# A change to a kernel

A Trainium2 kernel in raw Bass. Each change is traced through the code before it is run; then its result is given, and at the end why.

## The inputs

From the reference program:

~~~python
D_MODEL = 2048
BATCH = 1
SEQ = 256
DEPTH = 2
HEAD_DIM = 64
DIFF_HEADS = 8
DIFF_QK = 2 * DIFF_HEADS * HEAD_DIM
DIFF_V_DIM = 2 * HEAD_DIM
DIFF_V = DIFF_HEADS * DIFF_V_DIM
Q_BLOCK = 128
SWA_Q_HEADS = 16
SWA_KV_HEADS = 2
SWA_GROUP = SWA_Q_HEADS // SWA_KV_HEADS
SWA_WINDOW = 128
SWA_BLOCK = 128
SWA_Q = SWA_Q_HEADS * HEAD_DIM
SWA_KV = SWA_KV_HEADS * HEAD_DIM
EVEN_SPLITS = [DIFF_QK, DIFF_QK, DIFF_V, SWA_Q, SWA_KV, SWA_KV]
EVEN_IN = sum(EVEN_SPLITS)
MIX_WIDTH = DIFF_V + SWA_Q
LRU_WIDTH = D_MODEL
LRU_BLOCKS = 8
LRU_BLOCK_DIM = LRU_WIDTH // LRU_BLOCKS
CONV_WIDTH = 4
LRU_C = 8.0
D_FF = 4 * D_MODEL
N_EVEN = (DEPTH + 1) // 2
N_ODD = DEPTH // 2
EPS = 1e-6
DEPTH_2 = 1
ATTN_WIDTH = D_MODEL // 2
SSM_WIDTH = D_MODEL - ATTN_WIDTH
HEAD_DIM_2 = 128
N_HEADS = ATTN_WIDTH // HEAD_DIM_2
ROT_DIM = HEAD_DIM_2 // 4
ROPE_THETA = 500000.0
DILATED_PATTERNS = ((128, 1), (512, 4), (2048, 16))
ATT_BLOCK = 128
SSM_GROUP = 16
SSM_STATE = 64
DT_MIN = 1e-3
def setup_inputs(seed=0):
    out = dict(first_inputs(seed))
    for name, value in second_inputs(seed + 1).items():
        if name != "x":
            out[name + "_2"] = value
    return out
def setup_inputs(seed=0):
    import zlib
    import numpy as np
    out = dict(_drawn_inputs(seed))
    spreads = {}
    factors = {'even_sinks': 3.428,
     'odd_gate_b': 8.0,
     'norm1_g_2': 8.0,
     'a_re_2': 64.0,
     'a_im_2': 57.04,
     'log_dt_2': 64.0,
     'b_re_2': 64.0,
     'b_im_2': 64.0,
     'c_re_2': 64.0,
     'c_im_2': 64.0,
     'b_glu_2': 28.19,
     'norm2_g_2': 7.657,
     'final_g_2': 7.766}
    for name, (base, spread) in spreads.items():
        noise = np.random.default_rng([zlib.crc32(name.encode()), seed]).standard_normal(out[name].shape)
        drawn = base * np.exp(spread * noise) if base else spread * noise
        out[name] = __import__('jax').numpy.asarray(drawn.astype(out[name].dtype))
    for name, factor in factors.items():
        out[name] = (out[name] * factor).astype(out[name].dtype)
    return out
~~~

## The kernel

This version passes the check below. Parts that the changes do not touch are left out, as marked.

~~~python
from collections import namedtuple
from contextlib import ExitStack, contextmanager
import math
import numpy as np
import concourse.bass as bass
from concourse import mybir
F32 = mybir.dt.float32
F32R = mybir.dt.float32r
U16 = mybir.dt.uint16
ALU = mybir.AluOpType
ACT = mybir.ActivationFunctionType
AX_X = mybir.AxisListType.X
P = 128
SEQ = 256
M = SEQ // P
D = 2048
KT = D // P
CH = 512
# ... lines 19 to 21 left out
RAW_SLOTS, RING, AHEAD = 6, 5, 3
# ... lines 23 to 38 left out
SEMAPHORES = {
# ... lines 40 to 48 left out
    "raw0": "a unit is loaded into slot 0 of the ring (16 a DMA)",
# ... lines 50 to 60 left out
    "first_hi": "vector: the hi part of x's first two tiles is written",
    "hi_ready": "scalar: the hi part of a unit is written",
    "lo_ready": "vector: the lo part of a unit is written, its slot of the ring is free",
    "unit_used": "tensor: the products with a unit are done, its hi and lo slots are free",
# ... lines 65 to 70 left out
    "turned": "tensor: a staged chunk, or a part of x, is turned in PSUM",
    "split_hi": "scalar: the hi part of turned features is written",
    "split_done": "vector: their lo part too (or scalar: they are copied), the turned PSUM is free",
    "parted": "vector: the upper and the lower two bytes of a staged chunk stand apart in tmp",
# ... lines 75 to 108 left out
    "o_hi": "scalar: their hi part",
    "o_lo": "vector: their lo part",
    "w_hi": "scalar: the hi part of two tiles of the window attention",
    "w_lo": "vector: the lo part",
# ... lines 113 to 116 left out
    "gated": "gpsimd: input gate times xc of a part",
    "gate_free": "scalar: a gate of a part is out of PSUM",
    "lru_exp": "scalar: a and tanh(log a) of a part",
# ... lines 120 to 122 left out
    "lru_driven": "vector: sqrt(1 - a^2) times the gated input of a part",
    "lru_scanned": "vector: the scan of a part",
# ... lines 125 to 157 left out
    "y_square": "scalar: the square of a part of y",
    "y_scaled": "vector: the argument of its gelu's tanh",
    "y_tanh": "scalar: the tanh",
    "y_gelu": "vector: twice gelu of a part of y",
    "y_hi": "scalar: the hi part of two tiles of it",
    "y_lo": "vector: the lo part",
    "gate_ready": "scalar: the tanh of the glu's gate, of two tiles",
    "z_ready": "vector: four times the gate times gelu(y)",
    "z_hi": "scalar: the hi part of two tiles of that",
    "z_lo": "vector: the lo part",
# ... lines 168 to 175 left out
    "d_hi": "scalar: its hi part",
    "d_lo": "vector: its lo part, the bank is free",
# ... lines 178 to 185 left out
Pending = namedtuple("Pending", "kind ps to width")
# ... lines 187 to 199 left out
        before = dict(self.n)
# ... lines 201 to 207 left out
def build(nc, i, out):
# ... lines 209 to 219 left out
    with ExitStack() as ctx:
# ... lines 221 to 224 left out
        raw = at("raw", 0, [RAW_SLOTS, UNIT])
# ... lines 226 to 271 left out
        turned_bytes = [at(f"turned_bytes{j}", 112 + 4 * j, [4 * M, 2 * P], U16) for j in range(4)]
# ... lines 273 to 307 left out
        HEADS = ([("window", pr, m) for pr in range(8) for m in range(M)]
# ... lines 309 to 317 left out
        ROOTED, NORMED = {76: (0, 0, 6), 84: (1, 6, 8)}, {77: (0, 0, 6), 85: (1, 6, 8)}
# ... lines 319 to 324 left out
        def head_pair(p):
            kind, pr, _ = HEADS[2 * p]
# ... lines 327 to 334 left out
        class Program:
            BANKS = ((turn_ps[:].rearrange("p (a two) s -> p a (two s)", two=2), pair[0][:]), (pair[1][:], misc_ps[:]))
            TURNED = ("copy", "relu2", "gelu", "rope", "up", "kv")
            BY = {"kv": "psum_free_act", "copy": "psum_free_act", "relu2": "psum_free_act", "gelu": "psum_free_act",
                  "rope": "psum_free_act", "tokens": "psum_free_act", "silu": "psum_free_act",
                  "sum": "psum_free_dve", "first": "psum_free_dve", "up": "psum_free_dve", "add": "psum_free_dve", "set": "psum_free_dve", "into": "psum_free_dve"}
            STAGED = {"kv": "psum_free_act", "copy": "psum_free_act", "up": "psum_free_dve",
                      "relu2": "staged", "gelu": "staged", "rope": "staged"}
            def __init__(self, eng):
                self.eng, self.T = eng, Tally()
            @contextmanager
            def loop(self, trips, **stride):
                with self.eng.Fori(0, trips) as turn:
                    with self.T.loop(turn, trips, **stride):
                        yield turn
            def nothing(self, *_, **__):
                pass
            setup = params = chunk = gates = s5_params = glu = final = mix_at = heads_at = prepare = nothing
            def turn_slot(self, prev, units, kind):
                if prev is None or prev.kind in ("flip", "bytes"):
                    return -1
                if prev.to[0] == "conv":
                    return 2
                return 4 if prev.kind == "rope" or prev.kind == "gelu" == kind else min(3, units - 2)
            def lead_psum(self, k):
                if k % 3 == 0:
                    return [turn_ps[:, 2 * h].rearrange("p (k s) -> p k s", s=P) for h in range(2)]
                ps = (pair[1], misc_ps)[k % 3 - 1]
                return [ps[:, h, 0:SEQ].rearrange("p (k s) -> p k s", s=P) for h in range(2)]
            def late_psum(self, p, plain=False):
                if plain and p == 2:
                    return [turn_ps[:, 2 * h:2 * h + 2] for h in range(2)]
                ps = (pair[1], misc_ps, None, pair[1])[p] if plain else (pair[1], misc_ps)[p - 2]
                return [ps[:, h].rearrange("p (k s) -> p k s", s=SEQ) for h in range(2)]
            HALF = {"psum_free_act": "half_free_act", "psum_free_dve": "half_free_dve"}
            def half_chunk(self, kind):
                self.T.add("half_used")
                self.T.add(self.HALF[self.BY[kind]])
        class Sync(Program):
            def setup(self):
                k = 0
                for name, a, e, units in (("x_loaded_a", 0, 256, 1), ("x_loaded0", 256, 512, 1), ("x_loaded1", 512, 1024, 2),
                                          ("x_loaded2", 1024, 1536, 2), ("x_loaded3", 1536, 2048, 0)):
                    self.eng.dma_start(xres[:, :, a:e], x_in[:, :, a:e]).then_inc(sems[name], 16)
                    for _ in range(units):
                        self.unit(w_even_in[:, KU * k:KU * k + KU, 6 * CH:7 * CH])
                        k += 1
                self.preloaded = RAW_SLOTS
            def params(self, step):
                if step == 0:
                    for dst, src in (
                        (prow[32:64, 0], i["pre_mlp_g"].rearrange("l (t p) -> (l t) p", p=P)),
                        (prow[64:128, 0], i["odd_conv_w"][0].rearrange("j (t p) -> (j t) p", p=P)),
                        (prow[0:16, 1], i["odd_conv_b"][0].rearrange("(t p) -> t p", p=P)),
                        (prow[16:48, 1], i["odd_gate_b"][0].rearrange("g n (t p) -> (g n t) p", p=P)),
                        (prow[48:64, 1], i["odd_lru_lambda"][0].rearrange("(t p) -> t p", p=P)),
                        (prow[64:80, 1], i["norm1_g_2"][0].rearrange("(t p) -> t p", p=P)),
                        (prow[80:96, 1], i["norm2_g_2"][0].rearrange("(t p) -> t p", p=P)),
                        (prow[96:104, 1], i["b_glu_2"][0].rearrange("(t p) -> t p", p=P)),
                        (prow[104:112, 1], i["d_skip_2"][0].rearrange("(t g) q -> t (g q)", g=8)),
                        (prow[0:32, 2], i["a_re_2"][0].rearrange("(t g) n -> t (g n)", g=2)),
                        (prow[32:64, 2], i["a_im_2"][0].rearrange("(t g) n -> t (g n)", g=2)),
                        (log_dt[64:96], i["log_dt_2"][0].rearrange("(t g) -> t g", g=2)),
                    ):
                        self.eng.dma_start(dst, src).then_inc(sems["rows_loaded"], 16)
                    return
                for dst, src in (
                    (mask[:, 0], i["consts"][:, K_MASK:K_MASK + SEQ]),
                    (mask[:, 1], i["consts"][:, K_MASK + SEQ:K_MASK + 2 * SEQ]),
                    (small[:], i["consts"][:, K_SMALL:K_SMALL + N_SMALL]),
                    (subg[:], i["even_subln_g"].rearrange("a p -> p a")),
                    (sink[:], i["even_sinks"].partition_broadcast(P)),
                    (lamv[:, 0], i["even_lam_q1"].partition_broadcast(P)),
                    (lamv[:, 1], i["even_lam_k1"].partition_broadcast(P)),
                    (lamv[:, 2], i["even_lam_q2"].partition_broadcast(P)),
                    (lamv[:, 3], i["even_lam_k2"].partition_broadcast(P)),
                ):
                    self.eng.dma_start(dst, src).then_inc(sems["params_loaded"], 16)
            def unit(self, src, width=CH):
                u = self.T.n.get("unit", 0)
                if self.T.turn is not None or u >= RAW_SLOTS:
                    self.eng.wait_ge(sems["lo_ready"], self.T.at("unit", RAW_SLOTS - 1))
# ... lines 417 to 429 stand in the diff
                cols = slice(col0, col0 + width) if isinstance(col0, int) else bass.ds(col0, width)
                for j in range(units):
                    if self.preloaded:
                        self.preloaded -= 1
                        continue
                    each = UNIT // width
# ... lines 436 to 448 stand in the diff
                    for ri, name in enumerate(("b_re_2", "b_im_2")):
                        self.eng.dma_start(b_raw[:, ri], i[name][0].rearrange("(t g) n q -> (g n) t q", g=2)
                                           ).then_inc(sems["b_raw_loaded"], 16)
            def prepare(self, g, j):
                if j == 2 and g >= 2:
                    self.store(g - 2)
                if j == 5 and 1 <= g <= 8:
                    self.store_rotation(g - 1)
                if j == 7 and g < 8:
                    if g:
                        self.eng.wait_ge(sems["b_turned"], g)
                    for ri, name in enumerate(("c_re_2", "c_im_2")):
                        for twice in range(2):
                            self.eng.dma_start(c_in[:, ri, twice],
                                               i[name][0].rearrange("(t g) q n -> (g q) t n", g=8)[:, g]
                                               ).then_inc(sems["c_loaded"], 16)
            def store(self, g):
                self.eng.wait_ge(sems["b_copied"], g + 1)
                self.eng.dma_start(scratch_b[g], b_out[:].rearrange("p a b -> p (a b)")).then_inc(sems["b_stored"], 16)
                self.eng.wait_ge(sems["c_scaled"], g + 1)
                self.eng.wait_ge(sems["k0_copied"], g + 1)
                self.eng.dma_start(scratch_c[g], c_out[:].rearrange("p a b -> p (a b)")).then_inc(sems["c_stored"], 16)
            def store_rotation(self, g):
                self.eng.wait_ge(sems["rot_made"], g + 1)
                self.eng.dma_start(scratch_r[g], rot_o[:].rearrange("p a b c -> p (a b c)")
                                   ).then_inc(sems["rot_stored"], 16)
            def load_b(self, g):
                if g:
                    self.eng.wait_ge(sems["bu_ready"], g)
                for j in range(4):
                    for token in range(2):
                        row, kinds = 64 * token + 32 * (j % 2), slice((2 - 2 * token) * P, (4 - 2 * token) * P)
                        self.eng.dma_start(b_w[row:row + 32, j].rearrange("p a b -> p (a b)"),
                                           scratch_b[g, 32 * j:32 * j + 32, kinds]).then_inc(sems["b_loaded"], 16)
            def load_c(self, g):
                if g:
                    self.eng.wait_ge(sems["y_ready"], g)
                self.eng.dma_start(c_w[:].rearrange("p a b -> p (a b)"), scratch_c[g]).then_inc(sems["cw_loaded"], 16)
            def load_rotation(self, g):
                if g >= 2:
                    self.eng.wait_ge(sems["rot_used"], g - 1)
                self.eng.dma_start(rots[g % 2][:].rearrange("p a b c -> p (a b c)"), scratch_r[g]
                                   ).then_inc(sems[f"rot_loaded{g % 2}"], 16)
            def mix_at(self, slot):
                if slot == 16:
                    for name in ("b_stored", "c_stored", "rot_stored"):
                        self.eng.wait_ge(sems[name], 16 * 8)
                    self.eng.wait_ge(sems["x_ready"], self.T.at("x_ready"))
                    self.eng.wait_ge(sems["b_zeroed"], 1)
                    self.load_b(0)
                    self.load_rotation(0)
                    self.load_c(0)
                    self.load_rotation(1)
                    for k in range(2):
                        a = K_MASK + (2 + k) * SEQ
                        self.eng.dma_start(mask[:, k], i["consts"][:, a:a + SEQ]).then_inc(sems["masks_loaded"], 16)
                g = s5_step(slot, 12)
                if g is not None and g < 7:
                    self.load_b(g + 1)
                g = s5_step(slot, 16)
                if g is not None and g < 6:
                    self.load_rotation(g + 2)
                g = s5_step(slot, 18)
                if g is not None and g < 7:
                    self.load_c(g + 1)
            def gates(self, c):
                for g in range(2):
                    self.unit(w_gates[:, g, 4 * c:4 * c + 4], 2 * P)
            def glu(self, prev):
                for half in range(2):
                    for k in range(4):
                        t = KU * Y_ORDER[k]
                        self.unit(w_glu[:, t:t + KU, half * CH:half * CH + CH])
                        self.mix_at(GLU + 4 * half + k)
            def final(self):
                for m in range(M):
                    for who, n in (("out_ready_act", 0), ("out_ready_dve", 3), ("out_ready_act", 1), ("out_ready_dve", 2)):
                        if (m, n) == (1, 1):
                            continue
                        self.eng.wait_ge(sems[who], self.T.add(who))
# ... lines 529 to 531 left out
        class Scalar(Program):
# ... lines 533 to 550 left out
            def convs(self, n):
                for _ in range(n):
                    self.conv()
            def conv(self):
                T, u = self.T, self.T.n.get("unit", 0)
                if T.turn is None and u == UNITS:
                    return
                slot, r = u % RAW_SLOTS, u % RING
                self.eng.wait_ge(sems[f"raw{slot}"], T.add(f"raw{slot}", 16))
                if T.turn is not None or u >= RING:
                    self.eng.wait_ge(sems["unit_used"], T.at("unit", RING - 1))
                nc.scalar.activation(hi[:, r], raw[:, slot], ACT.Copy).then_inc(sems["hi_ready"], 1)
                T.add("unit")
            def evac(self, kind, ps, m, dst=None, width=CH):
# ... lines 565 to 569 left out
                if by == "psum_free_act":
# ... lines 571 to 587 left out
                    else:
                        to = stg[:, m, 0:width] if dst is None else dst[:, m]
                        a = nc.scalar.activation(to, ps[:, m, 0:width], func, scale=scale)
# ... lines 591 to 656 left out
            def chunk(self, kind, w, units=8, width=CH, prev=None, lead=None, to=None, dst=None, n=0, ss=True,
                      more=False, final=False, gate=None, lru=None, constant=False, slot=None, slot1=None, prep=None, bank=0,
                      stage=None, tail=False, parts=(), xlead=None, order=None, apart=False, **_):
                T, ps = self.T, pair[bank]
                T.add("pe", units)
                if lead and lead.kind != "plain":
# ... lines 663 to 666 left out
                    self.evac(kind, ps, 0, dst, width)
                    self.conv()
                else:
                    at = self.turn_slot(prev, units, kind)
                    for j in range(units - AHEAD + 1 if tail else units):
                        if j == units - 1 and kind != "flip":
# ... lines 673 to 675 left out
                            self.evac(kind, ps, 0, dst, width)
# ... lines 677 to 682 left out
                        if prep is not None:
                            self.prepare(prep, j)
                            if tail and j == 4:
                                self.prepare(prep, 6)
# ... lines 687 to 704 left out
                        if prev and prev.kind == "bytes":
# ... lines 706 to 725 left out
                if kind == "flip":
                    self.flip_pe = T.at("pe")
                    return Pending(kind, None, to, n)
                if tail:
                    self.evac(kind, ps, 0, dst, width)
                self.evac(kind, ps, 1, dst, width)
# ... lines 732 to 736 left out
                if apart:
                    return Pending("bytes", ps, to, n)
                if kind in self.TURNED:
                    return Pending(kind, ps, to, width)
# ... lines 741 to 749 left out
            def flip_read(self, prev):
# ... lines 751 to 753 left out
                for half, banks in enumerate(self.BANKS[prev.width % 2]):
# ... lines 755 to 864 left out
            def root(self, width):
                self.eng.wait_ge(sems["tot_ready"], self.T.add("tot_ready"))
                ins = nc.scalar.activation(st(ROOT, M), st(TOT, M), ACT.Sqrt, scale=1.0 / width, bias=eps_col)
# ... lines 868 to 935 left out
            def heads_at(self, slot):
# ... lines 937 to 945 left out
                if slot in ROOTED:
                    _, a, e = ROOTED[slot]
# ... lines 948 to 1091 left out
            def gelu_square(self, part):
                a, b = GELU_PARTS[part]
                self.eng.wait_ge(sems["y_read"], b)
                nc.scalar.activation(glu_tiles(a, b), u2[:, a:b], ACT.Square).then_inc(sems["y_square"], 1)
            def gelu_tanh(self, part):
                z = glu_tiles(*GELU_PARTS[part])
                self.eng.wait_ge(sems["y_scaled"], part + 1)
# ... lines 1099 to 1169 left out
        class Vector(Program):
# ... lines 1171 to 1184 left out
            def convs(self, n):
                for _ in range(n):
                    self.conv()
            def conv(self):
                T, u = self.T, self.T.n.get("unit", 0)
                if T.turn is None and u == UNITS:
                    return
                slot, r = u % RAW_SLOTS, u % RING
                self.eng.wait_ge(sems["hi_ready"], T.at("unit", -1))
                nc.vector.tensor_tensor(lo[:, r], raw[:, slot], hi[:, r].bitcast(F32),
                                        ALU.subtract).then_inc(sems["lo_ready"], 1)
                T.add("unit")
            def evac(self, kind, ps, m, dst=None, width=CH, pe=None):
# ... lines 1198 to 1287 left out
            def bytes_join(self, prev):
                T = self.T
                self.eng.wait_ge(sems["bytes_turned"], T.add("bytes_turned", 16))
                src = turned_bytes[prev.width][:].rearrange("p a (b t) -> p (a b) t", t=P)
# ... lines 1292 to 1303 left out
            def flip_sum(self, prev):
                T, sums = self.T, stg[:].rearrange("p m (f s) -> p m f s", s=SEQ)
                self.eng.wait_ge(sems["flip_read"], T.at("summed") + 1)
                for half, banks in enumerate(self.BANKS[prev.width % 2]):
# ... lines 1308 to 1348 left out
            def chunk(self, kind, w, units=8, width=CH, prev=None, lead=None, to=None, dst=None, n=0, ss=True,
                      more=False, final=False, gate=None, lru=None, constant=False, slot=None, slot1=None, bank=0,
                      stage=None, tail=False, parts=(), xlead=None, order=None, apart=False, **_):
                T, ps = self.T, pair[bank]
                T.add("pe", units)
                if lead and lead.kind != "plain":
# ... lines 1355 to 1358 left out
                    self.evac(kind, ps, 0, dst, width)
                    self.conv()
                else:
                    at = self.turn_slot(prev, units, kind)
                    for j in range(units - AHEAD + 1 if tail else units):
                        if j == units - 1 and kind != "flip":
                            self.evac(kind, ps, 0, dst, width)
# ... lines 1366 to 1382 left out
                        if prev and prev.kind == "bytes":
# ... lines 1384 to 1407 left out
                if kind == "flip":
                    return Pending(kind, None, to, n)
                if tail:
                    self.evac(kind, ps, 0, dst, width)
                    self.unread = kind, ps, 1, dst, width, T.at("pe")
                    return
                self.evac(kind, ps, 1, dst, width)
                if apart:
                    return Pending("bytes", ps, to, n)
                if kind in self.TURNED:
                    return Pending(kind, ps, to, width)
# ... lines 1419 to 1492 left out
            def tile_gain(self, m):
                T, part = self.T, acc[:, m, 3 * CH:4 * CH]
# ... lines 1495 to 1497 left out
                a = nc.vector.tensor_tensor(part if m else tmp[:, 0], part, gains[1], ALU.mult)
# ... lines 1499 to 1832 left out
            def gelu_scale(self, part):
                a, b = GELU_PARTS[part]
                z, u = glu_tiles(a, b), u2[:, a:b]
                self.eng.wait_ge(sems["y_square"], part + 1)
                nc.vector.scalar_tensor_tensor(z, z, GELU_1 / GELU_3, u, ALU.add, ALU.mult).then_inc(sems["y_scaled"], 1)
            def gelu_apply(self, part):
                a, b = GELU_PARTS[part]
                u = u2[:, a:b]
                self.eng.wait_ge(sems["y_tanh"], part + 1)
# ... lines 1842 to 1925 left out
            def final(self):
# ... lines 1927 to 1930 left out
                for m in range(M):
                    if m:
                        _, ps, _, dst, _, pe = self.unread
# ... lines 1934 to 1950 left out
        class Tensor(Program):
            def idle(self, n):
                zeros = ht_h[:, 0:2].rearrange("p k s -> p (k s)").bitcast(F32)
                for _ in range(n):
# ... lines 1955 to 1970 left out
            def unit(self, x, ps, t0, first, last, width, tokens=(0, 1)):
                T, each, (xh, xl) = self.T, UNIT // width, x
                r = T.n.get("unit", 0) % RING
                if 0 in tokens:
                    self.eng.wait_ge(sems["lo_ready"], T.at("unit", -1))
                h, l = (w[:, r].rearrange("p (t n) -> p t n", t=each) for w in (hi, lo))
                for k in range(each):
                    for m in tokens:
                        tok = slice(m * P, (m + 1) * P)
                        s, e = first and k == 0, last and k == each - 1
                        to = ps[:, m, 0:width]
# ... lines 1982 to 1988 left out
                T.add("unit")
# ... lines 1990 to 2011 left out
            def chunk(self, kind, w, x=None, units=8, width=CH, prev=None, lead=None, to=None, n=0, x_tiles=None,
                      slot=None, slot1=None, prep=None, bank=0, ready=None, tail=False, final=False, parts=(), order=None, apart=False, **_):
# ... lines 2014 to 2019 left out
                if prev and prev.kind == "bytes":
# ... lines 2021 to 2026 left out
                if prep == 8:
# ... lines 2028 to 2037 left out
                for group in groups:
                    whole = len(group) == 1
                    for m in range(1 if whole else M):
                        if m and 0 in group:
                            self.other_half_free()
                        for j in group:
# ... lines 2044 to 2060 left out
                            else:
                                self.unit(x, ps, self.tile(x_tiles, width, order[j] if order else j), j == 0, j == units - 1,
                                          width, (0, 1) if whole else (m,))
                            if whole or tail and m == 0:
                                self.prepare(prep, j)
# ... lines 2066 to 2072 left out
                        if not whole and m == 0:
                            T.n["unit"] -= len(group)
# ... lines 2075 to 2092 left out
                if apart:
                    return Pending("bytes", ps, to, n)
                return Pending(kind, ps, to, width) if kind in self.TURNED else None
            def flip_chunk(self, x, prev, to, n, units):
# ... lines 2097 to 2104 left out
                if prev and prev.kind == "bytes":
                    T.add("split_done")
                at = self.turn_slot(prev, units, "flip")
                for j in range(units):
# ... lines 2109 to 2111 left out
                    r = T.n["unit"] % RING
                    self.eng.wait_ge(sems["lo_ready"], T.at("unit", -1))
                    h, l = (w[:, r].rearrange("p (t n) -> p t n", t=KU) for w in (hi, lo))
                    for part in ((0, 1), (2, 3)) if j == 0 else ((0, 1, 2, 3),):
                        for k in range(KU):
                            t, s = KU * j + k, j == 0 and k == 0
                            for f in part:
# ... lines 2119 to 2123 left out
                        for k in range(KU):
                            t, e = KU * j + k, j == units - 1 and k == KU - 1
                            for f in part:
# ... lines 2127 to 2129 left out
                    T.add("unit")
                T.add("summed")
                T.add("staged")
                return Pending("flip", None, to, n)
# ... lines 2134 to 2184 left out
            def tile(self, x_tiles, width, j):
                return x_tiles[j] if x_tiles else UNIT // width * j
# ... lines 2187 to 2217 left out
            def first_unit(self, x, ps):
# ... lines 2219 to 2232 left out
                T.add("unit")
            def gates(self, c):
# ... lines 2235 to 2238 left out
                for g in range(2):
                    ps, r = (pair[1], misc_ps)[g], T.n["unit"] % RING
                    self.eng.wait_ge(sems["lo_ready"], T.at("unit", -1))
# ... lines 2242 to 2252 left out
                    T.add("unit")
# ... lines 2254 to 2431 left out
            def glu(self, prev):
                T = self.T
                for half in range(2):
# ... lines 2435 to 2439 left out
                    for kk in range(4):
                        r = T.n["unit"] % RING
                        self.eng.wait_ge(sems["lo_ready"], T.at("unit", -1))
# ... lines 2443 to 2457 left out
                        T.add("unit")
# ... lines 2459 to 2463 left out
        class Pool(Program):
# ... lines 2465 to 2557 left out
                    yield 0
            def gates(self, c):
                T, tiles = self.T, slice(4 * c, 4 * c + 4)
                self.eng.wait_ge(sems["gate_free"], 2 * c + 2)
                self.tt(lru_h[:, tiles], ht_h[:, tiles].bitcast(F32), ht_l[:, tiles].bitcast(F32), ALU.add)
                nc.gpsimd.tensor_tensor(lru_x[:, tiles], gate_i[:], lru_h[:, tiles], ALU.mult
                                        ).then_inc(sems["gated"], 1)
            def glu(self, prev):
                self.T.add("psum_free_act", 2)
            def chunk(self, kind, w, lead=None, slot=None, prep=None, units=8, **_):
                T = self.T
                if kind != "flip":
                    T.add(self.BY[kind])
                if lead and lead.kind == "post":
                    self.eng.wait_ge(sems["x_ready"], T.add("x_ready", len(TILES)))
                if prep is not None and prep < 8:
                    self.prepare(prep)
                if slot is not None:
                    for j in range(units):
                        self.mix_at(slot + j)
            def prepare(self, g):
                T, tiles = self.T, slice(4 * g, 4 * g + 4)
                if g:
                    self.eng.wait_ge(sems["k0_ready"], g)
                    self.eng.wait_ge(sems["c_scaled"], g)
                for kind in range(4):
                    a = nc.gpsimd.tensor_tensor(
                        b_pad[:, kind].rearrange("p j (h q) -> p j h q", h=2),
                        b_all[:, kind, tiles].unsqueeze(2).to_broadcast([P, 4, 2, 16]),
                        small[:, K_BM:K_BM + 2].unsqueeze(1).unsqueeze(3).to_broadcast([P, 4, 2, 16]), ALU.mult)
                a.then_inc(sems["b_padded"], 1)
                if g:
                    self.eng.wait_ge(sems["rot_stored"], 16 * g)
                for j in range(0, 4, 2):
                    t = 4 * g + j
                    re, im = (rot_o[:, k, j:j + 2].rearrange("p j (a b) -> p j a b", b=16) for k in range(2))
                    t1, t2 = (rot_t[:, k].rearrange("p j (a b) -> p j a b", b=16) for k in range(2))
                    fr, fi = (pw[0][:, k, t:t + 2].unsqueeze(2).to_broadcast([P, 2, 8, 16]) for k in range(2))
                    cr, ci = (pw[1][:, k, t:t + 2].unsqueeze(3).to_broadcast([P, 2, 8, 16]) for k in range(2))
                    nc.gpsimd.tensor_tensor(re, cr, fr, ALU.mult)
                    nc.gpsimd.tensor_tensor(t1, ci, fi, ALU.mult)
                    nc.gpsimd.tensor_tensor(im, ci, fr, ALU.mult)
                    self.tt(t2, cr, fi, ALU.mult)
                    nc.gpsimd.tensor_tensor(re, re, t1, ALU.subtract)
                    a = nc.gpsimd.tensor_tensor(im, im, t2, ALU.add)
                    if j == 0:
                        a.then_inc(sems["pool_step"], 1)
                        self.eng.wait_ge(sems["pool_step"], T.add("pool_step"))
                    else:
                        a.then_inc(sems["rot_made"], 1)
                self.eng.wait_ge(sems["rot_made"], g + 1)
                self.eng.wait_ge(sems["c_copied"], g + 1)
                if g:
                    self.eng.wait_ge(sems["c_stored"], 16 * g)
                cr, ci, ca, cb = (c_out[:, k].rearrange("p (j q) -> p j q", j=4) for k in range(4))
                ar, ai = (s5[:, n, tiles].unsqueeze(2).to_broadcast([P, 4, 32]) for n in (12, 13))
                t1, t2 = (rot_t[:, k, 0].rearrange("p (j q) -> p j q", j=4) for k in range(2))
                nc.gpsimd.tensor_tensor(t1, cr, ar, ALU.mult)
                nc.gpsimd.tensor_tensor(ca, ci, ai, ALU.mult)
                nc.gpsimd.tensor_tensor(cb, ci, ar, ALU.mult)
                self.tt(t2, cr, ai, ALU.mult)
                nc.gpsimd.tensor_tensor(ca, ca, t1, ALU.add)
                nc.gpsimd.tensor_tensor(cb, cb, t2, ALU.subtract).then_inc(sems["c_scaled"], 1)
            def mix_at(self, slot):
                if slot == 8:
                    self.eng.wait_ge(sems["c_scaled"], 8)
                    self.eng.wait_ge(sems["k0_ready"], 8)
                    self.eng.wait_ge(sems["rot_stored"], 16 * 8)
                    self.eng.wait_ge(sems["b_stored"], 16 * 8)
                    nc.gpsimd.memset(decays[:], 0.0)
                    nc.gpsimd.memset(b_w[:], 0.0).then_inc(sems["b_zeroed"], 1)
        XT, HT = (xt_h, xt_l), (ht_h, ht_l)
        def acc_cols(n):
            return acc[:, :, n * CH:(n + 1) * CH]
        def x_cols(n):
            return xres[:, :, n * CH:(n + 1) * CH]
        def ht_part(j):
            return ht_h[:, 4 * j:4 * j + 4], ht_l[:, 4 * j:4 * j + 4]
        def mlp_group(e, w1, w2, g, lead=None, params=False, prep=False, stage=None):
            prev = None
# ... lines 2638 to 2644 stand in the diff
                e.chunk("first" if lead else "sum", (w2, g * KT, n * CH), x=HT, dst=acc_cols(n), n=n,
                        prev=prev if n == 0 else None, ss=stage is not None, more=n < NCH - 1, stage=stage,
                        tail=stage is not None and n == NCH - 1, prep=4 + n if prep else None)
                if params and n == 1:
                    e.s5_params(1)
        def mlp_stage(e, layer, lead):
            mlp_group(e, w_mlp1[layer], w_mlp2[layer], 0, lead, params=layer == 1)
            for g in (1, 2):
                mlp_group(e, w_mlp1[layer], w_mlp2[layer], g)
            mlp_group(e, w_mlp1[layer], w_mlp2[layer], 3, prep=layer == 1, stage=2 * layer + 1)
        norm2 = Lead("plain", C_NORM2, 4, *XT)
        SPLIT = ((), ((0, "square", 0), (0, "turn", 3)),
                 ((1, "square", 0), (0, "split", 1), (1, "turn", 3)),
                 ((2, "square", 0), (1, "split", 1)),
                 ((2, "turn", 1), (3, "square", 0), (2, "split", 1), (3, "turn", 2), (3, "split", 3)))
        def swiglu_group(e, g, hidden, lead=None, last=False):
            prev = None
            for j in range(hidden):
                c = g * D + j * CH
                first = lead is not None and j == 0
                e.chunk("silu", (w_gate2, 0, c), x=XT, prev=prev, lead=lead if j == 0 else None,
                        parts=SPLIT[NCH] if first else (), xlead=lead)
                prev = e.chunk("up", (w_up2, 0, c), x=XT, to=ht_part(j), n=j, apart=not last or j < hidden - 1)
            for n in range(NCH):
                e.chunk("into", (w_down2, g * KT, n * CH), x=HT, dst=x_cols(n), n=n, units=2 * hidden, ss=False,
                        prev=prev if n == 0 else None, final=last, tail=last and n == NCH - 1)
        def model(e):
            e.setup()
            prev = None
            for c, at in ((6, 0), (8, 8), (7, 12), (0, 20), (2, 28), (4, 36), (1, 44), (3, 52), (5, 60)):
                w = (w_even_in, 0, c * CH)
                if c in (4, 5):
                    prev = e.chunk("tokens", w, x=XT, prev=prev, dst=v0[:, :, (c - 4) * CH:(c - 3) * CH], more=True,
                                   order=(4, 5, 6, 7, 0, 1, 2, 3) if c == 5 else None,
                                   slot1=at)
                elif c == 8:
                    prev = e.chunk("kv", w, x=XT, prev=prev, units=4, width=SEQ, to=(None, k_swa[:], 2), slot1=at)
                else:
                    t = 4 * c if c < 4 else 16 + 4 * (c - 6)
                    prev = e.chunk("copy", w, x=XT, prev=prev, to=(None, qk0[:, t:t + 4]), slot1=at,
                                   lead=Lead("first", C_PRE_MIX, 4, *XT) if at == 0 else None)
                if at <= 8:
                    e.params(at // 8)
            for n in range(NCH):
                e.chunk("set", (w_even_out, 8, n * CH), x=XT, x_tiles=(8, 10, 12, 14), units=4, dst=acc_cols(n), ss=False,
                        slot1=OUT_WIN + 4 * n, ready="window" if n == 0 else None)
            for n in range(NCH):
                e.chunk("add", (w_even_out, 0, n * CH), x=XT, x_tiles=(0, 2, 4, 6), units=4, dst=acc_cols(n), n=n,
                        more=n < NCH - 1, slot1=OUT_DIFF + 4 * n, ready="diff" if n == 0 else None, stage=0,
                        tail=n == NCH - 1)
            mlp_stage(e, 0, Lead("post", C_PRE_MLP, 4, *XT))
            prev = None
            for c in range(4):
                prev = e.chunk("copy", (w_odd_in, 0, D + c * CH), x=XT, prev=prev, to=("conv", 4 * c), constant=c == 1,
                               lead=Lead("post", C_PRE_MIX + KT, 4, *XT) if c == 0 else None,
                               gate=c - 2 if c >= 2 else None)
                if c:
                    e.gates(c - 1)
            for c in range(4):
                prev = e.chunk("gelu", (w_odd_in, 0, c * CH), x=XT, prev=prev, to=("lru", 4 * c),
                               gate=c + 2 if c < 2 else None, lru=c)
                if c == 0:
                    e.gates(3)
            for n in range(NCH):
                e.chunk("set", (w_odd_out, 0, n * CH), x=HT, dst=acc_cols(n), n=n, more=n < NCH - 1,
                        prev=prev if n == 0 else None, stage=2, tail=n == NCH - 1)
            mlp_stage(e, 1, Lead("post", C_PRE_MLP + KT, 4, *XT))
            prev = None
            for k, c in enumerate((6, 7, 4, 5, 2, 3, 0, 1)):
                w, lead = (w_in2, 0, c * CH), Lead("post", C_NORM1, 4, *XT) if k == 0 else None
                more = dict(x=XT, prev=prev, lead=lead, slot=8 * k, prep=8 + k if k < 2 else None)
                if c in (4, 5):
                    prev = e.chunk("tokens", w, dst=v2[:, :, (c - 4) * CH:(c - 3) * CH], more=True, **more)
                elif c < 4:
                    prev = e.chunk("rope", w, to=("plain", qk2[:, 4 * c:4 * c + 4]), **more)
                else:
                    prev = e.chunk("copy", w, to=("halves", u2[:, 4 * (c - 6):4 * (c - 6) + 4]), **more)
            e.glu(prev)
            for n in range(NCH):
                e.chunk("into", (w_out2, 8, n * CH), x=XT, x_tiles=(0, 2, 4, 6), units=4, dst=x_cols(n),
# ... lines 2725 to 2734 left out
        def _(sp):
            model(Sync(sp))
        @block.scalar
        def _(act):
            model(Scalar(act))
        @block.vector
        def _(dve):
            model(Vector(dve))
        @block.tensor
        def _(pe):
            model(Tensor(pe))
        @block.gpsimd
        def _(pool):
# ... lines 2748 to 2780 left out
~~~

## The check

Each version is built for the chip and then run in the instruction-level simulator with its race detector on. The run must end, and the outputs must be finite and agree with the reference within bounds. A version can fail by a data race, a semaphore race, a deadlock, NaN or inf, wrong values, a read of memory that it has not written, or a refusal by the build. The simulator fills memory that was never written with NaN and refuses most reads of bytes that still belong to an earlier tile.

## Change 1, to the kernel above

~~~diff
--- before.py
+++ after.py
@@ -417,13 +417,17 @@
                 dst = raw[:, u % RAW_SLOTS].rearrange("p (t n) -> p t n", n=width)
                 self.eng.dma_start(dst, src).then_inc(sems[f"raw{u % RAW_SLOTS}"], 16)
                 self.T.add("unit")
-            def bytes_turn(self, prev):
+                if self.apart and self.apart[0] == u:
+                    self.bytes_turn(self.apart[1])
+                    self.apart = None
+            apart = None
+            def bytes_turn(self, part):
                 self.eng.wait_ge(sems["parted"], self.T.add("parted"))
-                nc.sync.dma_start_transpose(turned_bytes[prev.width][:].rearrange("p a (b t) -> p (a b) t", t=P),
+                nc.sync.dma_start_transpose(turned_bytes[part][:].rearrange("p a (b t) -> p (a b) t", t=P),
                                             tmp[:].rearrange("p m n -> p (m n)").bitcast(U16)
                                             ).then_inc(sems["bytes_turned"], 16)
             def chunk(self, kind, w, units=8, width=CH, lead=None, slot=None, prep=None, order=None,
-                      prev=None, to=None, n=0, apart=False, **_):
+                      n=0, apart=False, **_):
                 src, t0, col0 = w
                 if lead and lead.kind == "post":
                     self.T.add("x_ready", len(TILES))
@@ -436,13 +440,12 @@
                     k = each * (order[j] if order else j)
                     tiles = slice(t0 + k, t0 + k + each) if isinstance(t0, int) else bass.ds(t0 + k, each)
                     self.unit(src[:, tiles, cols], width)
-                    if prev and j == 6:
-                        self.bytes_turn(prev)
                     if prep is not None:
                         self.prepare(prep, j)
                     if slot is not None:
                         self.mix_at(slot + j)
-                return Pending("bytes", None, to, n) if apart else None
+                if apart:
+                    self.apart = self.T.n["unit"] + AHEAD + RAW_SLOTS, n
             def s5_params(self, step):
                 if step == 0:
                     self.eng.wait_ge(sems["x_ready"], self.T.at("x_ready"))
@@ -2638,7 +2641,7 @@
             for j in range(4):
                 w, first = (w1, 0, g * D + j * CH), lead if j == 0 else None
                 prev = e.chunk("relu2", w, x=XT, to=ht_part(j), prev=prev, lead=first, prep=j if prep else None, n=j,
-                               apart=True)
+                               apart=not prep)
                 if params and j == 1:
                     e.s5_params(0)
             for n in range(NCH):
~~~

### Trace

1. The hunks in order.
   - `Sync.unit` gains a test `self.apart[0] == u` after each load, which calls `bytes_turn(self.apart[1])` and clears the field. It touches `parted`, `bytes_turned`, `tmp` and `turned_bytes`.
   - A class attribute `apart = None` appears, and `bytes_turn` takes a part number instead of a Pending.
   - `Sync.chunk` drops `prev` and `to`.
   - The call `if prev and j == 6: self.bytes_turn(prev)` is removed. The chunk's end now stores `self.apart = self.T.n["unit"] + AHEAD + RAW_SLOTS, n` and returns None.
   - In `mlp_group`, `apart=True` becomes `apart=not prep`.

2. Operands of the transpose. It is still issued with `nc.sync.dma_start_transpose`, with `tmp` viewed as U16 into `turned_bytes[part]`. The Trainium skill's DMA page ("DMA Transpose (X-bar)") wants a queue on SP or ACT, a 2-byte dtype and an SBUF destination. All three hold as before. `part` is the chunk's `n`, which is 0 to 3 in `mlp_group` (`n=j`) and `j` in `swiglu_group`. The Pending in the other engines carries the same `n` as `width`. The index is legal.

3. Does the lost return value break anything in Sync? `prev = e.chunk(...)` becomes None there, and `Sync.chunk` now swallows `prev` in `**_`. The printed `Sync.glu(self, prev)` does not use it. No fault lies here.

4. The group with `prep=True` (layer 1, group 3) now passes `apart=False` on every engine. Scalar, Vector and Tensor fall to `if kind in self.TURNED: return Pending(kind, ps, to, width)`, and `relu2` is in TURNED and has a `STAGED` entry `staged`. Sync stores nothing. The four sides agree that no transpose is due. The bodies of the evacuation are left out, so the memory effects of this path are not traced further.

5. Unit counter in Sync. `setup` issues 1+1+2+2 = 6 units through `self.unit`, each adding one, and `preloaded = RAW_SLOTS` = 6 skips the same six in the first chunk. After a chunk, `T.n["unit"]` is therefore the true index U of the next unit. `Sync.unit` reads `u` before `self.T.add("unit")`, so the test compares with the index of the load just issued. The target is U + 3 + 6 = U + 9.

6. Is U + 9 reachable without blocking the loads? Load U+9 waits for `lo_ready` at `T.at("unit", RAW_SLOTS - 1)`, which stands for the vector having finished units up to U+3. If the converters run AHEAD = 3 units in front, as the name suggests, that comes just after the previous chunk's last evacuation. Taken alone, the trigger does not ask for anything from the join itself beyond the vector reaching that conversion.

7. Trips in `swiglu_group`. Let an `up` chunk end at U, so the field holds (U+9, j). The `silu` chunk issues U..U+7 with `apart` False and leaves the field alone. The next `up` chunk issues U+8 and then U+9, which matches, and the turn goes out. At that chunk's end, the field is None and is set again. The spacing between two apart chunks is 16 units there, more than 9. After the last apart chunk, further chunks follow, so its trigger is met too.

8. Trips in `mlp_group`. Here four `relu2` chunks follow each other directly, all with `apart` True in layer 0, group 0. Width is 512 and `units` is 8, with two tiles per unit (16 tiles, KT), so each chunk issues 8 loads.
   - Chunk j=0 ends at U: the field is (U+9, 0).
   - Chunk j=1 issues indices U, U+1, ..., U+7. None equals U+9. At its end `T.n["unit"]` is U+8, and `self.apart` is assigned (U+17, 1).
   - Chunk j=2 issues U+8..U+15. Index U+9 is passed, but the field now names U+17. At its end it becomes (U+25, 2).
   - Chunk j=3 issues U+16..U+23. U+17 no longer matches. At its end the field is (U+33, 3).
   - The `sum` chunks would issue U+24 onward and meet U+33, with part 3 only.

9. Could something between the chunks save the value? `self.apart` is a single tuple, not a queue. The only writers are `apart = None`, the reset inside `unit`, and the assignment at the chunk's end, which does not look at what it holds. Between j=0 and j=1 nothing issues a unit: `params and j == 1` calls `s5_params` only in layer 1, and it comes after chunk 1. The transposes of parts 0, 1 and 2 are never emitted, so the overwrite happens at build time on every schedule.

10. Who waits for part 0? Scalar, Vector and Tensor are unchanged: after chunk j=0 they return `Pending("bytes", ps, to, n)`, and chunk j=1 receives it as `prev`. Vector's chunk has `if prev and prev.kind == "bytes"`, and `bytes_join` begins with `self.eng.wait_ge(sems["bytes_turned"], T.add("bytes_turned", 16))`. In the first MLP group this asks for 16, while no transpose has been issued. The only printed increments of `bytes_turned` are in `bytes_turn`.

11. Could part 3's transpose release that wait late? It needs Sync to pass load U+33, whose wait is for the vector's lo part of unit U+27. The vector is held in chunk j=1 at the join and cannot convert units that far ahead, since it is one in-order program. Sync fills the six raw slots and then stops at a `lo_ready` wait. Tensor then runs out of converted units, as its `unit` waits on `lo_ready`. Even the exact trip of the join, in left-out lines, does not matter: every trip of chunk 1 precedes unit U+27 by far.

12. Could another fault come first? The earlier chunks in `model` (`tokens`, `kv`, `copy`, `set`, `add`) pass no `apart`, so their Sync stream has no `bytes_turn`, as before. A race on `tmp`, with part 1 being parted over part 0, would need the vector to get beyond the join. It cannot.

13. Weighing: the swiglu use is spaced widely enough, but the single pending slot is overwritten after 8 units while it needs 10 loads to fire. The first MLP group should therefore stop with Vector waiting for `bytes_turned` at 16 and Sync waiting for `lo_ready`, on every schedule. The forecast is a deadlock.

Verdict before the run: it deadlocks (chance of passing: 3 in 100).

### Result

The version deadlocked.

~~~text
DeadlockException: Deadlock detected!
simulate(): machine quiescent with 50 timeline(s) still parked — deadlock:
  core 0 I-14187: parked on SemWait { wait: SyncWait { sync_type: semaphore, id: 123, ant_name: Some("lo_ready"), wait_mode: sem_ge_imm, wait_value: Some(116), wait_reg: None }, receive_overhead_ns: 29 }
  core 0 I-142
~~~

## Trying a fix

Steps 8 to 10 found this fault. The cut message prints `lo_ready` at 116, the count that load 121 or tensor unit 115 needs, in the second `relu2` chunk, units 108 to 115. A repair must keep every pending part until its own load.

~~~diff
--- before.py
+++ after.py
@@ -418,8 +418,8 @@
                 self.eng.dma_start(dst, src).then_inc(sems[f"raw{u % RAW_SLOTS}"], 16)
                 self.T.add("unit")
-                if self.apart and self.apart[0] == u:
-                    self.bytes_turn(self.apart[1])
-                    self.apart = None
-            apart = None
+                if self.apart and self.apart[0][0] == u:
+                    self.bytes_turn(self.apart[0][1])
+                    self.apart = self.apart[1:]
+            apart = ()
             def bytes_turn(self, part):
                 self.eng.wait_ge(sems["parted"], self.T.add("parted"))
@@ -446,5 +446,5 @@
                         self.mix_at(slot + j)
                 if apart:
-                    self.apart = self.T.n["unit"] + AHEAD + RAW_SLOTS, n
+                    self.apart += ((self.T.n["unit"] + AHEAD + RAW_SLOTS, n),)
             def s5_params(self, step):
                 if step == 0:
~~~

The queue keeps parts in order, so part 0 goes out after load 117. That load needs a `lo_ready` count of 112, and the stuck run had reached 115, so the join gets its transpose. Semaphore counts and space stay as they were. The risk is a fault that the deadlock hid: the `apart=not prep` path for `relu2`, whose evacuation is left out, or a left-out loop around the swiglu groups. Chance of passing: 85 in 100.

The patched version passed the check.

The run confirms that a queue of parts lets all transposes of the first MLP group go out, and that the `relu2` path under `apart=not prep` passes too; the patched version was not run on a chip. The patch cures the fault. It keeps the move of the transpose into `Sync.unit`, the planned distance of nine units and `apart=not prep`, and adds no wait. No run tested `apart=not prep` alone. The forecast's caution about the evacuation and a loop around the swiglu groups was a guess at left-out lines.

## Why change 1 failed

The deciding rule comes from the code: a wait cannot pass when the first increment it could see stands behind work that the waiting engine itself must do later. Before the change each chunk handed its Pending to the next as `prev`, and `if prev and j == 6` issued the transpose inside that chunk, so no part could be overwritten. A chip would hang too (not run); the Trainium skill's page on debugging hangs names unsatisfiable semaphore waits as a cause.

The trace in hindsight. Step 8 decided it and steps 9 to 11 followed it to the stop. One detail in step 8 is false: "The `sum` chunks would issue U+24 onward". In layer 0, group 0 a lead is passed, so those chunks are of kind `first`; the unit numbers are unaffected. Recounted with U = 108, the surviving target U+33 is 141, whose load needs `lo_ready` at 136. Steps 6 and 11 rest on left-out lines for how far Vector converts ahead and on which trip it joins; step 12 does too for the writes to `tmp`. The failing run settles that the stop comes first; its message is cut before any wait on `bytes_turned`, so that Vector stands there is read from the code, and the pass of the patched version bears it out. The pass of the patched version bears out step 6 in that a transpose placed nine units on does not block the loads, and it bears out step 4, which left the path without transposes untraced.

To carry over. When a deferred action moves into a single pending field with a trigger index, compare the trigger distance with the shortest spacing between assignments at every caller: here 10 loads were needed, `swiglu_group` gave 16 and `mlp_group` only 8.
